# A change to a kernel

A Trainium2 kernel in Tile. Each change is traced through the code before it is run; then its result is given, and at the end why.

## The inputs

From the reference program:

~~~python
D_MODEL = 1024
BATCH = 1
SEQ = 128
DEPTH = 2
DEC_BATCH = 1
DEC_SEQ = 512
PAST_LEN = 128
GRID_W = 64
D_MIX = D_MODEL
LRU_W = D_MIX // 2
LRU_BLOCKS = 8
LRU_BW = LRU_W // LRU_BLOCKS
LRU_CONV = 4
LRU_C = 8.0
NA_HEADS = 4
NA_HD = 64
NA_W = NA_HEADS * NA_HD
NA_ROWS = 8
NA_COLS = 16
DF_HEADS = 4
DF_HD = 32
DF_VD = 2 * DF_HD
DF_QK_W = DF_HEADS * 2 * DF_HD
DF_V_W = DF_HEADS * DF_VD
D_IN = 2 * LRU_W + 3 * NA_W + 2 * DF_QK_W + DF_V_W
D_CAT = LRU_W + NA_W + DF_V_W
D_FF = 2816
FFN_CONV = 3
QBLOCK = 128
ROPE_BASE = 10000.0
EPS = 1e-6
NEG_INF = -1e30
N_MOD = 6
kernel_name = "hybrid_diffusion_prefix_trunk_step"
~~~

The reference program's inputs, by name, type and shape:

~~~text
x_prompt: float32 [1, 128, 1024]
x_sample: float32 [1, 512, 1024]
state_lru: float32 [1, 2, 2, 512]
cache_na_k: float32 [1, 2, 4, 128, 64]
cache_na_v: float32 [1, 2, 4, 128, 64]
cache_df_k: float32 [1, 2, 4, 2, 128, 32]
cache_df_v: float32 [1, 2, 4, 128, 64]
c: float32 [1, 1024]
c_ctx: float32 [1024]
ada_w: float32 [2, 1024, 6144]
ada_b: float32 [2, 6144]
norm_mix: float32 [2, 1024]
norm_ffn: float32 [2, 1024]
w_in: float32 [2, 1024, 2560]
lru_conv_w: float32 [2, 4, 512]
lru_conv_b: float32 [2, 512]
lru_wa: float32 [2, 2, 8, 64, 64]
lru_ba: float32 [2, 2, 512]
lru_wx: float32 [2, 2, 8, 64, 64]
lru_bx: float32 [2, 2, 512]
lru_lambda: float32 [2, 2, 512]
na_q_norm: float32 [2, 64]
na_k_norm: float32 [2, 64]
na_rpb: float32 [2, 4, 15, 31]
df_q_norm: float32 [2, 32]
df_k_norm: float32 [2, 32]
df_lambda: float32 [2, 4, 32]
df_subln: float32 [2, 64]
w_out: float32 [2, 1024, 1024]
ffn_up: float32 [2, 1024, 5632]
ffn_conv_w: float32 [2, 3, 5632]
ffn_conv_b: float32 [2, 5632]
ffn_down: float32 [2, 2816, 1024]
~~~

## The kernel

This version passes the check below. Parts that the changes do not touch are left out, as marked.

~~~python
import math
from contextlib import ExitStack, contextmanager
import numpy as np
import concourse.bass as bass
import concourse.tile as tile
from concourse import mybir
from concourse._compat import with_exitstack
F32 = mybir.dt.float32
FR = mybir.dt.float32r
I32 = mybir.dt.int32
AF = mybir.ActivationFunctionType
OP = mybir.AluOpType
AX = mybir.AxisListType
P = 128
D = 1024
KD = D // P
TP = 128
TS = 512
T = TP + TS
NT = T // P
HALF = ((0, 256), (256, 640))
SEG = ((0, 128, 1), (128, 640, 0))
HSEG = (((0, 128, 1), (128, 256, 0)), ((256, 640, 0),))
DEPTH = 2
D_IN = 2560
FF = 2816
EPS = 1e-6
NEG = -1e30
V_ADAB, V_NMIX, V_NFFN, V_CW, V_CB, V_BA, V_BX, V_LAM, V_ST = 0, 48, 56, 64, 80, 84, 92, 100, 108
V_SUB, V_GQ, V_GK, V_R1 = 116, 117, 118, 119
V_W0, V_W1, V_W2, V_FB, V_N = 119, 163, 207, 251, 295
C_ID, C_COS, C_SIN, C_MASK, C_N = 0, 128, 256, 384, 480
KOFF = (0, 8, 24, 32)
KTYPE = (0, 1, 1, 2)
def shape_constants():
# ... lines 36 to 50 left out
    for ty, (q0, k0) in enumerate(((0, 0), (16, 8), (48, 32))):
# ... lines 52 to 54 left out
    return c
def dram(ap, off, dims):
    return bass.AP(tensor=ap.tensor, offset=ap.offset + off, ap=[list(d) for d in dims])
@with_exitstack
def trunk_kernel(ctx: ExitStack, tc: tile.TileContext, A, O):
    nc = tc.nc
    PS = bass.MemoryType.PSUM
    const = ctx.enter_context(tc.tile_pool(name="const", bufs=1))
    tiny = ctx.enter_context(tc.tile_pool(name="tiny", bufs=4))
    gen = ctx.enter_context(tc.tile_pool(name="gen", bufs=8))
    rawp = ctx.enter_context(tc.tile_pool(name="rawp", bufs=2))
    ring = ctx.enter_context(tc.tile_pool(name="ring", bufs=4))
    hpool = ctx.enter_context(tc.tile_pool(name="hpool", bufs=1))
    xpool = ctx.enter_context(tc.tile_pool(name="xpool", bufs=1))
    scratch = ctx.enter_context(tc.tile_pool(name="scratch", bufs=1, space=bass.MemoryType.DRAM))
    ps_m = ctx.enter_context(tc.tile_pool(name="ps_m", bufs=3, space=PS))
    ps_s = ctx.enter_context(tc.tile_pool(name="ps_s", bufs=2, space=PS))
    ps_t = ctx.enter_context(tc.tile_pool(name="ps_t", bufs=2, space=PS))
    ps_a = ctx.enter_context(tc.tile_pool(name="ps_a", bufs=1, space=PS))
    def g_tile(w=T, dt=F32, name="g"):
        t = gen.tile([P, T], dt, tag="g", name=name)
        return t if w == T else t[:, :w]
    def pT_tile(w):
        return gen.tile([P, T], F32, tag="pT", name="pT", bufs=2)[:, :w]
    def raw_tile(name="raw"):
        return rawp.tile([P, 2048], F32, tag="raw", name=name)
    def m_tile():
        return ps_m.tile([P, 512], F32, tag="m", name="m")
    def o_tile():
        return ps_a.tile([P, 512], F32, tag="ada", name="o")
    def t_tile():
        return ps_t.tile([P, 512], F32, tag="t", name="t")
    def s_tile():
        return ps_s.tile([P, 512], F32, tag="s", name="s")
    def copy(eng, out, in_):
        if eng == "a":
            nc.scalar.activation(out, in_, AF.Copy)
        elif eng == "v":
            nc.vector.tensor_copy(out, in_)
        else:
            nc.gpsimd.tensor_copy(out, in_)
    def sub(out, a, b, eng=None):
        (eng or nc.vector).tensor_tensor(out, a, b, op=OP.subtract)
    def rsqrt(v, n, name="rs"):
        yi = tiny.tile([P, n], I32, tag=f"yi{n}", name=name, bufs=2)
        nc.vector.tensor_scalar(yi, v.bitcast(I32), -0.5, float(0x5F3759DF), op0=OP.mult, op1=OP.add)
        y = yi.bitcast(F32)
        w = tiny.tile([P, n], F32, tag=f"yw{n}", name=name + "w", bufs=2)
        for _ in range(3):
            nc.vector.scalar_tensor_tensor(w, y, -0.5, y, op0=OP.mult, op1=OP.mult)
            nc.vector.tensor_tensor(w, w, v, op=OP.mult)
            nc.vector.scalar_tensor_tensor(y, w, 1.5, y, op0=OP.add, op1=OP.mult)
        return y
    cst = const.tile([P, C_N], F32, name="cst")
    nc.sync.dma_start(cst, A["consts"])
    ident = cst[:, C_ID:C_ID + P]
    ones = const.tile([P, P], F32, name="ones")
    nc.vector.memset(ones, 1.0)
    vec = [const.tile([P, V_N], F32, name=f"vec{l}") for l in range(DEPTH)]
    cT = const.tile([P, KD, 32], F32, name="cT")
    mod = [const.tile([P, 48, 2], F32, name=f"mod{l}") for l in range(DEPTH)]
    scl = [const.tile([P, 2, KD, 2], F32, name=f"scl{l}") for l in range(DEPTH)]
    csp = const.tile([P, 2, 16], F32, name="csp")
    nlam = const.tile([P, DEPTH], F32, name="nlam")
    rope = [[None, None] for l in range(DEPTH)]
    gna = const.tile([P, DEPTH, 64], F32, name="gna")
    gdf = const.tile([P, DEPTH, 2, 32], F32, name="gdf")
    xt = xpool.tile([P, KD, T], F32, tag="xt", name="xt")
    xd = scratch.tile([DEPTH, P, KD, T], F32, name="xd")
    ssqt = const.tile([P, T], F32, name="ssq")
    ssq = [ssqt[:, lo:hi] for lo, hi in HALF]
    nstate = const.tile([P, DEPTH, 2, 4], F32, name="nstate")
    cin = g_tile(P, name="cin")
    nc.sync.dma_start(cin[0:8], dram(A["c"], 0, ((128, 8), (1, 128))))
    nc.sync.dma_start(cin[8:16], dram(A["c_ctx"], 0, ((128, 8), (1, 128))))
    h = [hpool.tile([P, KD, T], FR, tag=f"h{i}", name=f"pre{i}").bitcast(F32).rearrange("p k t -> p (k t)")
         for i in range(2)]
    xin = [h[0][:, t * D:t * D + D] for t in range(NT)]
    for t in range(NT):
        src = A["x_prompt"] if t == 0 else A["x_sample"]
        nc.sync.dma_start(xin[t], dram(src, max(t - 1, 0) * P * D, ((D, P), (1, D))))
    def rows_in(l, groups, at0):
        row = g_tile(P, name="vr")
        top = 0
        for at, src, off, n in groups:
            if n > 0:
                nc.sync.dma_start(row[at - at0:at - at0 + n], dram(A[src], off, ((128, n), (1, 128))))
            else:
                n = 1
                for h in range(2):
                    nc.sync.dma_start(row[at - at0:at - at0 + 1, h * 64:h * 64 + 64],
                                      dram(A[src], off, ((64, 1), (1, 64))))
            top = at - at0 + n
        return row, top, at0
    def rows_out(l, rows):
        row, n, at = rows
        pt = s_tile()
        nc.tensor.transpose(pt[:, :n], row[:n, :], ident[:n, :n])
        copy("v", vec[l][:, at:at + n], pt[:, :n])
    def vecs_a(l):
        return [rows_in(l, ((V_ADAB, "ada_b", l * 6144, 48), (V_NMIX, "norm_mix", l * D, 8),
                            (V_NFFN, "norm_ffn", l * D, 8)), 0)]
    def vecs_b(l):
        return [rows_in(l, ((V_CW, "lru_conv_w", l * 2048, 16), (V_CB, "lru_conv_b", l * 512, 4),
                            (V_BA, "lru_ba", l * 1024, 8), (V_BX, "lru_bx", l * 1024, 8),
                            (V_LAM, "lru_lambda", l * 1024, 8), (V_ST, "state_lru", l * 1024, 8),
                            (V_SUB, "df_subln", l * 64, 0), (V_GQ, "na_q_norm", l * 64, 0),
                            (V_GK, "na_k_norm", l * 64, 0)), V_CW),
                rows_in(l, ((V_W0, "ffn_conv_w", l * 6 * FF, 88),), V_W0),
                rows_in(l, ((V_W2, "ffn_conv_w", l * 6 * FF + 88 * 128, 44), (V_FB, "ffn_conv_b", l * 2 * FF, 44)), V_W2)]
    def ada_load(l, g, k, w):
        nc.sync.dma_start(w, dram(A["ada_w"], (l * D + k * P) * 6144 + g * 2048, ((6144, P), (1, 2048))))
        return w
    def ada_group(l, g, ws=None):
        acc = ps_a.tile([P, 512], F32, tag="ada", name="ada")
        for k in range(KD):
            w = ws[k] if ws else ada_load(l, g, k, raw_tile("adaw"))
            for q in range(4):
                nc.tensor.matmul(acc[32 * q:32 * q + 32], cT[:, k], w[:, q * 512:q * 512 + 512],
                                 start=(k == 0), stop=(k == KD - 1))
            yield
        row = g_tile(512, name="adar")
        copy("a", row, acc)
        pt = s_tile()
        for u in range(4):
            nc.tensor.transpose(pt[:, u * P:u * P + P], row[:, u * P:u * P + P], ident)
        o = mod[l][:, g * 16:g * 16 + 16, :]
        for s in range(2):
            nc.vector.tensor_tensor(
                o[:, :, s].rearrange("p (g u) -> p u g", u=4),
                pt.rearrange("p (u g c) -> p u g c", u=4, g=4)[:, :, :, s],
                vec[l][:, V_ADAB + g * 16:V_ADAB + g * 16 + 16].rearrange("p (g u) -> p u g", u=4), op=OP.add)
        if g in (0, 2):
            w = 0 if g == 0 else 1
            sc = mod[l][:, 8:16] if g == 0 else mod[l][:, 32:40]
            gv = vec[l][:, V_NMIX:V_NMIX + 8] if g == 0 else vec[l][:, V_NFFN:V_NFFN + 8]
            for s in range(2):
                nc.vector.scalar_tensor_tensor(scl[l][:, w, :, s], sc[:, :, s], 1.0, gv, op0=OP.add, op1=OP.mult)
    @contextmanager
    def later(n):
        tc.cur_priority += n
        yield
        tc.cur_priority -= n
    def finish(gens):
        for g in gens:
            for _ in g:
                pass
    rbs = [None, None]
    side = [None, None]
    def norm_stats(hf):
        lo, hi = HALF[hf]
        nb = (hi - lo) // P
        pt = t_tile()
        for b in range(nb):
            nc.tensor.matmul(pt[:, b:b + 1], ssq[hf][:, b * P:b * P + P], ones[:, 0:1], start=True, stop=True)
        v = tiny.tile([P, nb], F32, tag=f"nv{nb}", name="nv")
        nc.vector.tensor_scalar(v, pt[:, :nb], 1.0 / D, EPS, op0=OP.mult, op1=OP.add)
        r = rsqrt(v, nb, "nr")
        rbs[hf] = t_tile()
        for b in range(nb):
            dg = g_tile(P, name="dg")
            nc.vector.tensor_scalar(dg, ident, r[:, b:b + 1], None, op0=OP.mult)
            nc.tensor.matmul(rbs[hf][:, b * P:b * P + P], ones, dg, start=True, stop=True)
    def norm_apply(xt, l, which, hf, h, ks=range(KD)):
        lo, hi = HALF[hf]
        sh = 0 if which == 0 else 24
        for k in ks:
            x = g_tile(hi - lo, name="xn")
            rb = rbs[hf][:, :hi - lo]
            hk, lk = h[0][:, k, lo:hi], h[1][:, k, lo:hi]
            if hf == 0:
                nc.vector.tensor_tensor(x, xt[:, k, lo:hi], rb, op=OP.mult)
                for a, b, s in HSEG[hf]:
                    xs = x[:, a - lo:b - lo]
                    nc.scalar.activation(xs, xs, AF.Identity, bias=mod[l][:, sh + k, s:s + 1],
                                         scale=scl[l][:, which, k, s:s + 1])
                copy("va"[k % 2], hk, x)
                sub(lk, x, hk.bitcast(F32))
                continue
            bs = mod[l][:, sh + k, 0:1]
            nc.vector.scalar_tensor_tensor(x, xt[:, k, lo:hi], scl[l][:, which, k, 0:1], rb, op0=OP.mult, op1=OP.mult)
            if k % 4 == 2:
                nc.scalar.activation(x, x, AF.Identity, bias=bs)
                copy("a", hk, x)
                sub(lk, x, hk.bitcast(F32), nc.gpsimd)
            else:
                nc.scalar.activation(hk, x, AF.Identity, bias=bs)
                nc.vector.scalar_tensor_tensor(lk, x, bs, hk.bitcast(F32), op0=OP.add, op1=OP.subtract)
    def norm_half(xt, l, which, hf, h):
        norm_stats(hf)
        norm_apply(xt, l, which, hf, h)
    pt = t_tile()
    nc.tensor.transpose(pt[:, :16], cin[0:16, :], ident[:16, :16])
    nc.vector.memset(cT, 0.0)
    sg = tiny.tile([P, 16], F32, tag="sg", name="sg")
    nc.scalar.activation(sg, pt[:, :16], AF.Sigmoid)
    nc.vector.tensor_tensor(cT[:, :, 0:2].rearrange("p k s -> p s k"),
                            sg.rearrange("p (s k) -> p s k", s=2),
                            pt[:, :16].rearrange("p (s k) -> p s k", s=2), op=OP.mult)
    def lx_load(l):
        raws = []
        for jp in range(2):
            raw = raw_tile("lx").rearrange("p (j k c) -> p j k c", j=2, k=8)
            for jj in range(2):
                nc.sync.dma_start(raw[:, jj], dram(A["w_in"], l * D * D_IN + (jp * 2 + jj) * P,
                                                   ((D_IN, P), (P * D_IN, 8), (1, P))))
                raws.append(raw[:, jj])
        return raws
    early = vecs_a(0)
    with tc.tile_pool(name="pro", bufs=1) as pro:
        ws = [h[1][:, k * 2048:k * 2048 + 2048] for k in range(2)]
        ws += [pro.tile([P, 2048], F32, name=f"pro{k}") for k in range(2, KD)]
        for k in range(KD):
            ada_load(0, 0, k, ws[k])
        raws = lx_load(0)
        for r in early:
            rows_out(0, r)
        for t in range(NT):
            tok = slice(t * P, t * P + P)
            hf = 0 if t < 2 else 1
            sst = ssq[hf][:, t * P - HALF[hf][0]:(t + 1) * P - HALF[hf][0]]
            for q in range(2):
                pt = (m_tile, s_tile)[q]()
                for u in range(4):
                    nc.tensor.transpose(pt[:, u * P:u * P + P], xin[t][:, (q * 4 + u) * P:(q * 4 + u + 1) * P], ident)
                copy("av"[q], xt[:, q * 4:q * 4 + 4, tok], pt.rearrange("p (u c) -> p u c", u=4))
            for q in range(2):
                s = g_tile(512, name="sq")
                nc.scalar.activation(s.rearrange("p (u c) -> p u c", u=4), xt[:, q * 4:q * 4 + 4, tok], AF.Square)
                a = sst if q == 0 else g_tile(P, name="sa")
                nc.vector.reduce_sum(a, s.rearrange("p (u c) -> p c u", u=4), axis=AX.X)
            nc.vector.tensor_tensor(sst, sst, a, op=OP.add)
        for hf in range(2):
            norm_stats(hf)
        finish([ada_group(0, 0, ws)])
    vl = [vec[l][:, V_LAM:V_LAM + 8] for l in range(DEPTH)]
    def lru_consts(l):
        w = [tiny.tile([P, 8], F32, tag=f"sp{i}", name=f"sp{i}", bufs=1) for i in range(4)]
        ab, z, r, s = w
        nc.vector.scalar_tensor_tensor(ab, vl[l], -1.0, vl[l], op0=OP.mult, op1=OP.max)
        nc.scalar.activation(z, ab, AF.Exp, scale=-1.0)
        nc.vector.tensor_scalar(r, z, 2.0, None, op0=OP.add)
        nc.vector.reciprocal(r, r)
        nc.vector.tensor_tensor(z, z, r, op=OP.mult)
        nc.vector.tensor_tensor(r, z, z, op=OP.mult)
        nc.vector.tensor_scalar(s, r, 1.0 / 15, 1.0 / 13, op0=OP.mult, op1=OP.add)
        for k in (11, 9, 7, 5, 3, 1):
            nc.vector.tensor_tensor(s, s, r, op=OP.mult)
            nc.vector.tensor_scalar(s, s, 1.0 / k, None, op0=OP.add)
        nc.vector.tensor_tensor(s, s, z, op=OP.mult)
        nc.vector.tensor_scalar(ab, vl[l], -1.0, 0.0, op0=OP.mult, op1=OP.max)
        nc.vector.scalar_tensor_tensor(ab, s, 2.0, ab, op0=OP.mult, op1=OP.add)
        nc.vector.tensor_scalar(csp[:, 0, l * 8:l * 8 + 8], ab, 8.0, None, op0=OP.mult)
        nc.vector.tensor_scalar(csp[:, 1, l * 8:l * 8 + 8], ab, -8.0, None, op0=OP.mult)
    def attn_consts(l):
        lam_init = 0.8 - 0.6 * math.exp(-0.3 * l)
        lv = g_tile(128, name="lv")
        nc.sync.dma_start(lv, dram(A["df_lambda"], l * 128, ((0, P), (1, 128))))
        lv = lv.rearrange("p (a b d) -> p a b d", a=2, b=2)
        pr = g_tile(64, name="lp").rearrange("p (a d) -> p a d", a=2)
        nc.vector.tensor_tensor(pr, lv[:, :, 0], lv[:, :, 1], op=OP.mult)
        e = tiny.tile([P, 2], F32, tag="lam", name="lam", bufs=1)
        nc.vector.reduce_sum(e, pr, axis=AX.X)
        nc.scalar.activation(e, e, AF.Exp)
        sub(nlam[:, l:l + 1], e[:, 1:2], e[:, 0:1])
        nc.vector.tensor_scalar(nlam[:, l:l + 1], nlam[:, l:l + 1], -lam_init, None, op0=OP.add)
        nc.sync.dma_start(gna[:, l], dram(A["na_k_norm"], l * 64, ((0, P), (1, 64))))
        nc.sync.dma_start(gdf[:, l, 0], dram(A["df_q_norm"], l * 32, ((0, P), (1, 32))))
        nc.sync.dma_start(gdf[:, l, 1], dram(A["df_k_norm"], l * 32, ((0, P), (1, 32))))
        nc.vector.tensor_scalar(gdf[:, l, 0], gdf[:, l, 0], 32 ** -0.5, None, op0=OP.mult)
        nc.vector.tensor_scalar(vec[l][:, V_GQ:V_GQ + 1], vec[l][:, V_GQ:V_GQ + 1], 0.125, None, op0=OP.mult)
        cos = cst[:, C_COS:C_COS + P].rearrange("p (t f) -> p t f", t=4)
        sin = cst[:, C_SIN:C_SIN + P].rearrange("p (t a h f) -> p t a h f", t=4, a=2, h=2)
        for w in range(2):
            rope[l][w] = const.tile([P, 2, 4, 32], F32, tag=f"rope{w}", name=f"rope{l}{w}")
# ... lines 330 to 336 left out
    def unit(src, k, eng="a"):
        wh = ring.tile([P, 1024], FR, tag="wh", name="wh")
        wl = ring.tile([P, 1024], FR, tag="wl", name="wl")
        n = int(np.prod(src.shape[1:]))
        wh, wl = [w[:, :n].rearrange("p (k c) -> p k c", k=k) for w in (wh, wl)]
        copy(eng, wh, src)
        sub(wl, src, wh.bitcast(F32))
        return wh, wl
    def wsplit(raw, nk, ncol, by_k=False, eng="a"):
        raw = raw[:, :nk * ncol].rearrange("p (k c) -> p k c", k=nk)
        kk, cc = (nk // 2, ncol) if by_k else (nk, ncol // 2)
        parts = [unit(raw[:, i * kk:i * kk + kk] if by_k else raw[:, :, i * cc:i * cc + cc], kk, eng)
                 for i in range(2)]
        def get(k, c0, c1):
            i = k // kk if by_k else c0 // cc
            k, o = (k - i * kk, 0) if by_k else (k, i * cc)
            return tuple(w[:, k, c0 - o:c1 - o] for w in parts[i])
        return get
    def weights(src, off, row, nk, ncol, by_k=False, eng="a"):
        wl = raw_tile("w")
        nc.sync.dma_start(wl[:, :nk * ncol].rearrange("p (k c) -> p k c", k=nk),
                          dram(src, off, ((row, P), (P * row, nk), (1, ncol))))
        return wsplit(wl, nk, ncol, by_k, eng)
    def cols(x, k, lo, hi):
        if k is None:
            return x[:, 0, lo:hi], x[:, 1, lo:hi]
        return x[0][:, k, lo:hi], x[1][:, k, lo:hi]
    def mm3(out, pairs):
        n = len(pairs)
        for i, (st, mv) in enumerate(pairs):
            nc.tensor.matmul(out, st[0], mv[0], start=(i == 0), stop=False)
            nc.tensor.matmul(out, st[0], mv[1], start=False, stop=False)
            nc.tensor.matmul(out, st[1], mv[0], start=False, stop=(i == n - 1))
    def mm3_all(groups, ks):
        for k in ks:
            for out, st, mv in groups:
                a, b = st(k), mv(k)
                nc.tensor.matmul(out, a[0], b[0], start=(k == ks[0]), stop=False)
                nc.tensor.matmul(out, a[1], b[0], start=False, stop=False)
                nc.tensor.matmul(out, a[0], b[1], start=False, stop=(k == ks[-1]))
    def store_x(l, xt):
        for q in range(2):
            nc.sync.dma_start(xd[l, :, q * 4:q * 4 + 4, :], xt[:, q * 4:q * 4 + 4, :])
    def load_x(l):
        xt = xpool.tile([P, KD, T], F32, tag="xt", name="xt")
        for q in range(2):
            nc.sync.dma_start(xt[:, q * 4:q * 4 + 4, :], xd[l, :, q * 4:q * 4 + 4, :])
        return xt
    def write_out(xt, hf):
        for t in range(HALF[hf][0] // P, HALF[hf][1] // P):
            row = raw_tile("yo")[:, :D]
            for q in range(2):
                pt = m_tile()
                for u in range(4):
                    nc.tensor.transpose(pt[:, u * P:u * P + P], xt[:, q * 4 + u, t * P:t * P + P], ident)
                copy("av"[q], row[:, q * 512:q * 512 + 512], pt)
            dst = O["yp"] if t == 0 else O["ys"]
            nc.sync.dma_start(dram(dst, max(t - 1, 0) * P * D, ((D, P), (1, D))), row)
    def h_tiles():
        return [hpool.tile([P, KD, T], FR, tag=f"h{i}", name=f"h{i}") for i in range(2)]
    def accumulate(xt, l, gate, m, hf, ps, stats):
        lo, hi = HALF[hf]
        for a, b, s in HSEG[hf]:
            nc.vector.scalar_tensor_tensor(xt[:, m, a:b], ps[:, a - lo:b - lo], mod[l][:, gate + m, s:s + 1],
                                           xt[:, m, a:b], op0=OP.mult, op1=OP.add)
        if stats:
            if m == 1:
                side[hf] = g_tile(hi - lo, name="sp")
            q = ssq[hf] if m == 0 else side[hf] if m == 1 else g_tile(hi - lo, name="sq")
            nc.scalar.activation(q, xt[:, m, lo:hi], AF.Square)
            if m in (3, 5):
                nc.gpsimd.tensor_tensor(side[hf], side[hf], q, op=OP.add)
            elif m > 1:
                nc.vector.tensor_tensor(ssq[hf], ssq[hf], q, op=OP.add)
            if m == 6:
                nc.vector.tensor_tensor(ssq[hf], ssq[hf], side[hf], op=OP.add)
    def up_weights(l, i):
        raw = raw_tile("up")
        w3 = raw.rearrange("p (k c) -> p k c", k=8)
        for v in range(2):
            nc.sync.dma_start(w3[:, :, v * P:v * P + P], dram(A["ffn_up"], l * D * 2 * FF + v * FF + i * P,
                                                            ((2 * FF, P), (P * 2 * FF, 8), (1, P))))
        return wsplit(raw, 8, 256)
    def mixer(xt, l, h, mix, ada, pre):
# ... lines 421 to 424 left out
        def big(name, dt=F32):
            return mix.tile([P, 2, T], dt, tag="big", name=name, bufs=8)
        def zb(name, dt=F32):
            return mix.tile([P, 2, T], dt, tag="zb", name=name, bufs=3)
        def z_tile(name):
            return mix.tile([P, 256], F32, tag="z", name=name, bufs=2)
        def small(name):
            return tiny.tile([P, 1], F32, tag=name, name=name)
        def heads(x, nh):
            return x.rearrange("p (h d) -> p h d", h=nh)
        def flat(x):
            return x.rearrange("p a b -> p (a b)")
        glgs = [big(f"glg{i}") for i in range(2)]
        glg = [glgs[j // 2][:, j % 2] for j in range(4)]
        gw = ring.tile([P, 1024], F32, tag="wh", name="gw")
        gw = gw.rearrange("p (k n j) -> p k n j", k=2, n=8)
        for kd, src in enumerate((A["lru_wa"], A["lru_wx"])):
            for par in range(2):
                nc.sync.dma_start(gw[par * 64:par * 64 + 64, kd],
                                  dram(src, l * 65536 + par * 4096, ((64, 64), (8192, 8), (1, 64))))
        def feat_half(st, hf, use):
            lo, hi = HALF[hf]
            ps = m_tile()[:, :hi - lo]
            mm3(ps, [(st(k), cols(h, k, lo, hi)) for k in range(KD)])
            use(lo, hi, ps)
        def lx_halves(*jh):
            groups = []
            for j, hf in jh:
                lo, hi = HALF[hf]
                groups.append((m_tile()[:, :hi - lo], lambda k, j=j: tuple(w[:, k] for w in units[j]),
                               lambda k, lo=lo, hi=hi: cols(h, k, lo, hi)))
            mm3_all(groups, range(KD))
            for (j, hf), g in zip(jh, groups):
                copy("a", glg[j][:, HALF[hf][0]:HALF[hf][1]], g[0])
        tail = []
        def act(*args, **kw):
            i = nc.scalar.activation(*args, **kw)
            if tail:
                tc.add_manual_dep(i.ins, tail[-1].ins.name, mybir.DependencyInfo(
                    mybir.DependencyClass.NoSync, mybir.DependencyReason.DATA), reason="table order")
            tail.append(i)
        state = {}
        def lru_conv(j):
            lx = glg[j]
            xc = g_tile(name="xc")
            wc = lambda t: vec[l][:, V_CW + t * 4 + j:V_CW + t * 4 + j + 1]
            nc.scalar.activation(xc, lx, AF.Identity, bias=vec[l][:, V_CB + j:V_CB + j + 1], scale=wc(1))
            for t, sft in ((0, -1), (2, 1), (3, 2)):
                for a, b, _ in SEG:
                    oa, ob = max(a, a - sft), min(b, b - sft)
                    nc.vector.scalar_tensor_tensor(xc[:, oa:ob], lx[:, oa + sft:ob + sft], wc(t), xc[:, oa:ob],
                                                   op0=OP.mult, op1=OP.add)
            state[j] = xc
# ... lines 478 to 496 left out
        def lru_decay(j):
            r, i, th = state[j]
            for dr in range(2):
                ci = l * 8 + dr * 4 + j
                act(r[:, dr], r[:, dr], AF.Exp, scale=csp[:, 1, ci:ci + 1])
                q = g_tile(name="q")
                nc.vector.tensor_tensor(q, r[:, dr], r[:, dr], op=OP.mult)
                nc.vector.scalar_tensor_tensor(th[:, dr], q, 1.0, th[:, dr], op0=OP.add, op1=OP.mult)
# ... lines 505 to 523 left out
        def prep():
            if jobs:
                ready.append(jobs.pop(0)())
        def take():
            if not ready:
                prep()
            return ready.pop(0)
# ... lines 531 to 542 left out
        for jp in range(2):
# ... lines 544 to 552 left out
        naset = xpool.tile([P, KD * T], F32, tag="xt", name="naset")
        def part(at, *dims):
            n = int(np.prod(dims))
            names = "abcd"[:len(dims)]
            return naset[:, at:at + n].rearrange(f"p ({' '.join(names)}) -> p {' '.join(names)}",
                                                 **dict(zip(names[1:], dims[1:])))
# ... lines 559 to 567 left out
        dvc = mix.tile([P, 256], F32, name="dvc")
        dkp = mix.tile([P, 256], F32, name="dkp")
        nvd = scratch.tile([TS, 256], F32, name=f"nvd{l}")
        t2d = scratch.tile([60, 16, 48], F32, name=f"t2d{l}")
# ... lines 572 to 576 left out
        def cache(src, nh, hd):
            return dram(A[src], l * 32768, ((hd, P), (P * hd, nh), (1, hd)))
# ... lines 579 to 582 left out
        def tok_chunk(body):
            w = take()
            for t0, n in ((0, 2), (2, 2), (4, 1)):
                ps = m_tile()
                for t in range(t0, t0 + n):
                    c = (t - t0) * 256
                    mm3(ps[:, c:c + 256], [(cols(h, k, t * P, t * P + P), w(k, 0, 256)) for k in range(KD)])
                body(t0, n, ps[:, :n * 256])
                if t0 == 0:
                    prep()
                next(ada, None)
        def normed_chunk(nh, hd):
            z = flat(zb("z")).rearrange("p (t c) -> p t c", t=NT)
            v = tiny.tile([P, NT * nh], F32, tag=f"v{nh}", name="v", bufs=2)
            def body(t, n, ps):
                copy("a", flat(z[:, t:t + n]), ps)
                nc.scalar.activation(ps, ps, AF.Square)
                nc.vector.reduce_sum(v[:, t * nh:(t + n) * nh], heads(ps, n * nh), axis=AX.X)
# ... lines 601 to 606 left out
        def transpose2(z):
            pt = t_tile()
            for f in range(2):
                nc.tensor.transpose(pt[:, f * P:f * P + P], z[:, f * P:f * P + P], ident)
            return pt[:, :256]
        copy("v", kc, heads(transpose2(kcr), 2))
        def out_cache(name, x, nh, hd):
            nc.sync.dma_start(dram(O[name], l * 32768, ((hd, P), (P * hd, nh), (1, hd))), heads(x, nh))
        gq = vec[l][:, V_GQ:V_GQ + 1]
        gk = vec[l][:, V_GK:V_GK + 1]
        def na_q():
            z = normed_chunk(4, 64)
            for t in range(NT):
                pt = transpose2(z[:, t])
                if t == 0:
                    nc.scalar.activation(qp, heads(pt, 2), AF.Copy, scale=gq)
                    continue
                i = t - 1
                for f in range(2):
                    o = qb[:, f, :, 6 - 2 * i:8 - 2 * i, :][:, :, ::-1, ::-1].rearrange("p b r c -> p r b c")
                    nc.scalar.activation(o, pt[:, f * P:f * P + P].rearrange("p (r b c) -> p r b c", r=2, b=4),
                                         AF.Copy, scale=gq)
        def na_k():
            z = normed_chunk(4, 64)
            ko = z_tile("ko")
            nc.vector.tensor_tensor(heads(ko, 4), heads(z[:, 0], 4), gna[:, l][:, None, :].to_broadcast([P, 4, 64]),
                                    op=OP.mult)
            out_cache("nk", ko, 4, 64)
            for t in range(NT):
                nc.scalar.activation(kt[:, :, t * P:t * P + P], heads(transpose2(z[:, t]), 2), AF.Copy, scale=gk)
        def na_v(t0, n, ps):
            for t in range(t0, t0 + n):
                src = ps[:, (t - t0) * 256:(t - t0) * 256 + 256]
                if t == 0:
                    copy("a", vp, src)
                    out_cache("nv", vp, 4, 64)
                else:
                    v = z_tile("nv")
                    copy("a", v, src)
                    nc.sync.dma_start(nvd[(t - 1) * P:t * P, :], v)
# ... lines 647 to 666 left out
        def stack(src, lead):
            st = g_tile(512, FR, name="st").rearrange("p (h w d) -> p h w d", h=4, w=4)
            hi, lo = (st[:, :, 0::3], st[:, :, 1:3]) if lead else (st[:, :, 0::2], st[:, :, 1::2])
            src = heads(src, 4)[:, :, None].to_broadcast([P, 4, 2, 32])
            copy("a", hi, src)
            sub(lo, src, hi.bitcast(F32))
            pt = t_tile()
            for hc in range(4):
                nc.tensor.transpose(pt[:, hc * P:hc * P + P], st[:, hc].rearrange("p w d -> p (w d)").bitcast(F32),
                                    ident)
            return heads(pt, 4)
        def df_k():
# ... lines 679 to 690 left out
            return ks
        def df_v(t, n, ps):
            copy("a", flat(dv[:, t:t + n]), ps)
            if t == 0:
                out_cache("dv", dv[:, 0], 4, 64)
        def transposed(p, nch):
            pT = pT_tile(nch * P)
            for c0 in range(0, nch, 4):
                n = min(4, nch - c0)
                pt = t_tile()
                for c in range(n):
                    nc.tensor.transpose(pt[:, c * P:c * P + P], p[:, (c0 + c) * P:(c0 + c + 1) * P], ident)
                copy("a", pT[:, c0 * P:(c0 + n) * P], pt[:, :n * P])
            return pT
        def normalised(p, src, nm, sm, scale=1.0):
            nc.scalar.activation(p, src, AF.Exp, bias=nm, scale=scale, accum_out=sm)
            nc.vector.reciprocal(sm, sm)
            nc.vector.tensor_scalar(p, p, sm, None, op0=OP.mult)
# ... lines 709 to 774 left out
        r0s = [tiny.tile([P, NT, 2], F32, tag="r0", name="r0", bufs=2) for f in range(2)]
# ... lines 776 to 827 left out
        def df_norm(f):
            yt = yts[f]
            sq = g_tile(name="sq")
            nc.scalar.activation(sq, yt, AF.Square)
            v = tiny.tile([P, 10], F32, tag="yv", name="yv", bufs=2)
            nc.vector.reduce_sum(v, heads(sq, 10), axis=AX.X)
            nc.vector.tensor_scalar(v, v, 1.0 / 64, EPS, op0=OP.mult, op1=OP.add)
            rs = rsqrt(v, 10, "yr")
            nc.vector.tensor_scalar(rs, rs, 1.0 - lam_init, None, op0=OP.mult)
            nc.vector.tensor_tensor(heads(yt, 10), heads(yt, 10), rs[:, :, None].to_broadcast([P, 10, 64]), op=OP.mult)
        def df_cat(f):
            for b0, b1 in ((0, 4), (4, 5)):
                pt = t_tile()
                for b in range(b0, b1):
                    nc.tensor.transpose(pt[:, (b - b0) * P:(b - b0 + 1) * P], yts[f][:, b * P:b * P + P], ident)
                hi, lo = cols(catd, f, b0 * P, b1 * P)
                nc.scalar.activation(hi, pt[:, :(b1 - b0) * P], AF.Copy, scale=subln)
                nc.vector.scalar_tensor_tensor(lo, pt[:, :(b1 - b0) * P], subln, hi.bitcast(F32), op0=OP.mult,
                                               op1=OP.subtract)
        def df_run(f, es):
            for b in range(NT):
                nxt = df_scores(f, b + 1) if b + 1 < NT else df_scores(1, 0) if f == 0 else None
                df_values(f, b, es)
                es = nxt
                if f == 1 and b == 1:
                    df_norm(0)
            return es
        es = df_run(0, df_scores(0, 0))
        for jp in range(2):
# ... lines 857 to 867 left out
        for jp, src in ((2, yna), (0, glgs[0]), (1, glgs[1])):
# ... lines 869 to 878 left out
        xt = load_x(l)
        def out_parts(batch, w, src, ks, m0, stats, ps=m_tile):
            groups = []
            for mm, hf in batch:
                lo, hi = HALF[hf]
                groups.append((ps()[:, :hi - lo], lambda k, mm=mm: w(k, mm * P, mm * P + P),
                               lambda k, lo=lo, hi=hi: cols(src, k, lo, hi)))
            mm3_all(groups, ks)
            for (mm, hf), g in zip(batch, groups):
                accumulate(xt, l, 16, m0 + mm, hf, g[0], stats)
        ka = (4, 5, 0, 1, 2, 3)
        for cg in range(4):
            wa = take()
            if cg == 0:
                out_parts([(0, 0), (0, 1), (1, 1)], wa, cat, ka, 0, False)
                prep()
                out_parts([(1, 0)], wa, cat, ka, 0, False)
                continue
            for mm in range(2):
                if mm:
                    prep()
                for hf in range(2 if cg < 3 else 1):
                    out_parts([(mm, hf)], wa, cat, ka, cg * 2, False)
        w = take()
        for m in range(8):
            out_parts([(m, 0)], w, catd, range(2), 0, True)
        norm_stats(0)
        for mm in range(2):
            out_parts([(mm, 1)], wa, cat, ka, 6, False, s_tile)
        prep()
        h = h_tiles()
# ... lines 910 to 915 left out
    def ffn(xt, l, h, fp, ada, last, pre):
        def up_halves(*parts):
            groups = []
            for w, v, r, hf in parts:
                lo, hi = HALF[hf]
                groups.append((m_tile()[:, :hi - lo], lambda k, w=w, v=v: w(k, v * P, v * P + P),
                               lambda k, lo=lo, hi=hi: cols(h, k, lo, hi)))
            mm3_all(groups, range(KD))
            for (w, v, r, hf), g in zip(parts, groups):
                copy("a", r[:, HALF[hf][0]:HALF[hf][1]], g[0])
        def f_tile(name):
            return fp.tile([P, T], F32, tag="f", name=name, bufs=7)
        def up(i, ah, al, w, rs):
            us = []
            if rs and i == 0:
                up_halves(*[(w, v, rs[v], 1) for v in range(2)])
            for v in range(2):
                r = rs[v] if rs else f_tile("raw")
                if not rs:
                    up_halves((w, v, r, 0))
                if not rs or i:
                    up_halves((w, v, r, 1))
                m = v * 22 + i
                u = f_tile("u")
                nc.scalar.activation(u, r, AF.Identity, bias=vec[l][:, V_FB + m:V_FB + m + 1],
                                     scale=vec[l][:, V_W1 + m:V_W1 + m + 1])
                for vv, sft in ((V_W0, -1), (V_W2, 1)):
                    for a, b, _ in SEG:
                        oa, ob = max(a, a - sft), min(b, b - sft)
                        nc.vector.scalar_tensor_tensor(u[:, oa:ob], r[:, oa + sft:ob + sft], vec[l][:, vv + m:vv + m + 1],
                                                       u[:, oa:ob], op0=OP.mult, op1=OP.add)
                us.append(u)
            nc.scalar.activation(us[1], us[1], AF.Gelu_apprx_tanh)
            nc.vector.tensor_tensor(us[0], us[0], us[1], op=OP.mult)
            copy("a", ah, us[0])
            sub(al, us[0], ah.bitcast(F32))
        fd = l * FF * D
        for p0, n in ((0, 8), (8, 8), (16, 6)):
            act = []
            for i in range(n):
                a = [fp.tile([P, T], FR, tag=f"act{w}", name=f"act{w}", bufs=8) for w in range(2)]
                if p0 + i == 0:
                    early = [[f_tile("raw") for v in range(2)] for _ in pre]
                    first = [(w, v, rs[v], 0) for w, rs in zip(pre, early) for v in range(2)]
                    up_halves(*first[:3])
                    up_halves(first[3])
                if p0 + i < len(pre):
                    up(p0 + i, *a, pre[p0 + i], early[p0 + i])
                else:
                    up(p0 + i, *a, up_weights(l, p0 + i), None)
                act.append(a)
                next(ada, None)
            def down(k0, nk, cg, ncol):
                return weights(A["ffn_down"], fd + (p0 + k0) * P * D + cg * ncol, D, nk, ncol)
            def part(w, c0, k0, nk, m, hf, stats):
                lo, hi = HALF[hf]
                ps = m_tile()[:, :hi - lo]
                mm3(ps, [(w(k, c0, c0 + P), [x[:, lo:hi] for x in act[k0 + k]]) for k in range(nk)])
                accumulate(xt, l, 40, m, hf, ps, stats)
            if n == 8:
                for m in range(8):
                    w = down(0, 8, m // 2, 256) if m % 2 == 0 else w
                    for hf in range(2):
                        part(w, m % 2 * P, 0, 8, m, hf, False)
            else:
                w = down(0, 2, 0, 1024)
                for m in range(8):
                    for hf in range(2):
                        part(w, m * P, 0, 2, m, hf, False)
                w = [down(2, 4, cg, 512) for cg in range(2)]
                for hf in range(2):
                    for m in range(8):
                        part(w[m // 4], m % 4 * P, 2, 4, m, hf, not last)
                        if hf and not last:
                            norm_apply(xt, l + 1, 0, 0, hn, [m])
                    if last:
                        write_out(xt, hf)
                    elif hf == 0:
                        finish([ada])
                        norm_stats(0)
                        raws = lx_load(l + 1)
                        hn = h_tiles()
                    else:
                        nxt = [unit(raws[j], 8) for j in range(3)], raws[3]
                        norm_half(xt, l + 1, 0, 1, hn)
        return (None, None) if last else (hn, nxt)
    def chain(*gens):
        for g in gens:
            yield from g
    h = h_tiles()
    units = [unit(raws[j], 8) for j in range(3)]
    norm_apply(xt, 0, 0, 0, h)
    norm_apply(xt, 0, 0, 1, h)
    pre = units, raws[3]
    for r in vecs_b(0):
        rows_out(0, r)
    lru_consts(0)
    for l in range(DEPTH):
        last = l + 1 == DEPTH
        ada = chain(ada_group(l, 1), ada_group(l, 2))
        with tc.tile_pool(name="mix", bufs=1) as mix:
            xt, h, pre = mixer(xt, l, h, mix, ada, pre)
        if not last:
            for r in vecs_a(l + 1) + vecs_b(l + 1):
                rows_out(l + 1, r)
            lru_consts(l + 1)
        ada = iter(()) if last else ada_group(l + 1, 0)
        with tc.tile_pool(name="ffn", bufs=1) as fp:
            h, pre = ffn(xt, l, h, fp, ada, last, pre)
    for l in range(DEPTH):
        for dr in range(2):
            nc.sync.dma_start(dram(O["st"], l * 1024 + dr * 512, ((1, P), (128, 4))), nstate[:, l, dr])
_INS = ["x_prompt", "x_sample", "state_lru", "cache_na_k", "cache_na_v", "cache_df_k", "cache_df_v", "c", "c_ctx",
        "ada_w", "ada_b", "norm_mix", "norm_ffn", "w_in", "lru_conv_w", "lru_conv_b", "lru_wa", "lru_ba", "lru_wx",
        "lru_bx", "lru_lambda", "na_q_norm", "na_k_norm", "na_rpb", "df_q_norm", "df_k_norm", "df_lambda", "df_subln",
        "w_out", "ffn_up", "ffn_conv_w", "ffn_conv_b", "ffn_down"]
_OUTS = [("yp", (1, 128, 1024)), ("ys", (1, 512, 1024)), ("st", (1, 2, 2, 512)), ("nk", (1, 2, 4, 128, 64)),
         ("nv", (1, 2, 4, 128, 64)), ("dk", (1, 2, 4, 2, 128, 32)), ("dv", (1, 2, 4, 128, 64))]
def kernel(**inputs):
    import concourse.bacc as _bacc
    from concourse.bass_utils import run_bass_kernel_spmd as _run
    nc = _bacc.Bacc("TRN2", target_bir_lowering=False, num_devices=1)
    arrays, ins, outs = {}, {}, {}
    data = {n: inputs[n] for n in _INS}
    data["consts"] = shape_constants()
    for name, a in data.items():
        a = np.ascontiguousarray(a)
        arrays[f"in_{name}_dram"] = a
        ins[name] = nc.dram_tensor(f"in_{name}_dram", a.shape, mybir.dt.from_np(a.dtype), kind="ExternalInput").ap()
    for i, (name, shape) in enumerate(_OUTS):
        outs[name] = nc.dram_tensor(f"out_{i}_dram", shape, F32, kind="ExternalOutput").ap()
# ... lines 1047 to 1051 left out
~~~

## The check

Each version is built for the chip and then run in the instruction-level simulator with its race detector on. The run must end, and the outputs must be finite and agree with the reference within bounds. A version can fail by a data race, a semaphore race, a deadlock, NaN or inf, wrong values, a read of memory that it has not written, or a refusal by the build. The simulator fills memory that was never written with NaN and refuses most reads of bytes that still belong to an earlier tile. Tile gives a tile its slot at its first write; tiles of one tag take their slots in the order in which the code first writes them, while other ready work may be reordered; a deadlock over slots is found when the kernel is built.

## Change 1, to the kernel above

~~~diff
--- before.py
+++ after.py
@@ -165,10 +165,10 @@
     def ada_load(l, g, k, w):
         nc.sync.dma_start(w, dram(A["ada_w"], (l * D + k * P) * 6144 + g * 2048, ((6144, P), (1, 2048))))
         return w
-    def ada_group(l, g, ws=None):
+    def ada_group(l, g):
         acc = ps_a.tile([P, 512], F32, tag="ada", name="ada")
         for k in range(KD):
-            w = ws[k] if ws else ada_load(l, g, k, raw_tile("adaw"))
+            w = ada_load(l, g, k, raw_tile("adaw"))
             for q in range(4):
                 nc.tensor.matmul(acc[32 * q:32 * q + 32], cT[:, k], w[:, q * 512:q * 512 + 512],
                                  start=(k == 0), stop=(k == KD - 1))
@@ -185,11 +185,30 @@
                 pt.rearrange("p (u g c) -> p u g c", u=4, g=4)[:, :, :, s],
                 vec[l][:, V_ADAB + g * 16:V_ADAB + g * 16 + 16].rearrange("p (g u) -> p u g", u=4), op=OP.add)
         if g in (0, 2):
-            w = 0 if g == 0 else 1
-            sc = mod[l][:, 8:16] if g == 0 else mod[l][:, 32:40]
-            gv = vec[l][:, V_NMIX:V_NMIX + 8] if g == 0 else vec[l][:, V_NFFN:V_NFFN + 8]
-            for s in range(2):
-                nc.vector.scalar_tensor_tensor(scl[l][:, w, :, s], sc[:, :, s], 1.0, gv, op0=OP.add, op1=OP.mult)
+            ada_scale(l, g // 2, 0, KD)
+    def ada_scale(l, w, k0, k1):
+        sc = mod[l][:, 8 + 24 * w + k0:8 + 24 * w + k1]
+        at = V_NFFN if w else V_NMIX
+        for s in range(2):
+            nc.vector.scalar_tensor_tensor(scl[l][:, w, k0:k1, s], sc[:, :, s], 1.0, vec[l][:, at + k0:at + k1],
+                                           op0=OP.add, op1=OP.mult)
+    def ada_first(half, ws):
+        acc = o_tile() if half == 0 else m_tile()
+        for k in range(KD):
+            for v in range(2):
+                nc.tensor.matmul(acc[32 * v:32 * v + 32], cT[:, k], ws[k][:, half, v], start=(k == 0),
+                                 stop=(k == KD - 1))
+        row = g_tile(512, name="adar")[:64]
+        copy("a", row, acc[:64])
+        pt = s_tile()[:, :256]
+        for u in range(4):
+            nc.tensor.transpose(pt[:, u * 64:u * 64 + 64], row[:, u * P:u * P + P], ident[:64, :64])
+        for s in range(2):
+            for v in range(2):
+                at = v * 8 + half * 4
+                nc.vector.tensor_tensor(mod[0][:, at:at + 4, s], pt.rearrange("p (u v c) -> p u v c", u=4, v=2)[:, :, v, s],
+                                        vec[0][:, V_ADAB + at:V_ADAB + at + 4], op=OP.add)
+        ada_scale(0, 0, half * 4, half * 4 + 4)
     @contextmanager
     def later(n):
         tc.cur_priority += n
@@ -251,9 +270,9 @@
     nc.vector.tensor_tensor(cT[:, :, 0:2].rearrange("p k s -> p s k"),
                             sg.rearrange("p (s k) -> p s k", s=2),
                             pt[:, :16].rearrange("p (s k) -> p s k", s=2), op=OP.mult)
-    def lx_load(l):
+    def lx_load(l, pairs=range(2)):
         raws = []
-        for jp in range(2):
+        for jp in pairs:
             raw = raw_tile("lx").rearrange("p (j k c) -> p j k c", j=2, k=8)
             for jj in range(2):
                 nc.sync.dma_start(raw[:, jj], dram(A["w_in"], l * D * D_IN + (jp * 2 + jj) * P,
@@ -264,9 +283,14 @@
     with tc.tile_pool(name="pro", bufs=1) as pro:
         ws = [h[1][:, k * 2048:k * 2048 + 2048] for k in range(2)]
         ws += [pro.tile([P, 2048], F32, name=f"pro{k}") for k in range(2, KD)]
-        for k in range(KD):
-            ada_load(0, 0, k, ws[k])
-        raws = lx_load(0)
+        ws = [w.rearrange("p (h v c) -> p h v c", h=2, v=2) for w in ws]
+        for half in range(2):
+            for k in range(KD):
+                nc.sync.dma_start(ws[k][:, half], dram(A["ada_w"], k * P * 6144 + half * 512,
+                                                       ((6144, P), (1024, 2), (1, 512))))
+            if half == 0:
+                raws = lx_load(0, [0])
+        raws += lx_load(0, [1])
         for r in early:
             rows_out(0, r)
         for t in range(NT):
@@ -286,7 +310,8 @@
             nc.vector.tensor_tensor(sst, sst, a, op=OP.add)
         for hf in range(2):
             norm_stats(hf)
-        finish([ada_group(0, 0, ws)])
+        for half in range(2):
+            ada_first(half, ws)
     vl = [vec[l][:, V_LAM:V_LAM + 8] for l in range(DEPTH)]
     def lru_consts(l):
         w = [tiny.tile([P, 8], F32, tag=f"sp{i}", name=f"sp{i}", bufs=1) for i in range(4)]
@@ -382,16 +407,15 @@
         for q in range(2):
             nc.sync.dma_start(xt[:, q * 4:q * 4 + 4, :], xd[l, :, q * 4:q * 4 + 4, :])
         return xt
-    def write_out(xt, hf):
+    def write_out(xt, hf, q):
         for t in range(HALF[hf][0] // P, HALF[hf][1] // P):
-            row = raw_tile("yo")[:, :D]
-            for q in range(2):
-                pt = m_tile()
-                for u in range(4):
-                    nc.tensor.transpose(pt[:, u * P:u * P + P], xt[:, q * 4 + u, t * P:t * P + P], ident)
-                copy("av"[q], row[:, q * 512:q * 512 + 512], pt)
+            pt = t_tile()
+            for u in range(4):
+                nc.tensor.transpose(pt[:, u * P:u * P + P], xt[:, q * 4 + u, t * P:t * P + P], ident)
+            row = g_tile(512, name="yo")
+            copy("av"[t % 2], row, pt)
             dst = O["yp"] if t == 0 else O["ys"]
-            nc.sync.dma_start(dram(dst, max(t - 1, 0) * P * D, ((D, P), (1, D))), row)
+            nc.sync.dma_start(dram(dst, max(t - 1, 0) * P * D + q * 512, ((D, P), (1, 512))), row)
     def h_tiles():
         return [hpool.tile([P, KD, T], FR, tag=f"h{i}", name=f"h{i}") for i in range(2)]
     def accumulate(xt, l, gate, m, hf, ps, stats):
@@ -950,6 +974,7 @@
             copy("a", ah, us[0])
             sub(al, us[0], ah.bitcast(F32))
         fd = l * FF * D
+        banks = [m_tile, m_tile, s_tile, m_tile, s_tile]
         for p0, n in ((0, 8), (8, 8), (16, 6)):
             act = []
             for i in range(n):
@@ -967,30 +992,38 @@
                 next(ada, None)
             def down(k0, nk, cg, ncol):
                 return weights(A["ffn_down"], fd + (p0 + k0) * P * D + cg * ncol, D, nk, ncol)
-            def part(w, c0, k0, nk, m, hf, stats):
-                lo, hi = HALF[hf]
-                ps = m_tile()[:, :hi - lo]
-                mm3(ps, [(w(k, c0, c0 + P), [x[:, lo:hi] for x in act[k0 + k]]) for k in range(nk)])
-                accumulate(xt, l, 40, m, hf, ps, stats)
+            def parts(batch, w, k0, nk, stats):
+                groups = []
+                for m, c0, hf in batch:
+                    lo, hi = HALF[hf]
+                    banks.append(banks.pop(0))
+                    groups.append((banks[-1]()[:, :hi - lo], lambda k, c0=c0: w(k, c0, c0 + P),
+                                   lambda k, lo=lo, hi=hi: [x[:, lo:hi] for x in act[k0 + k]]))
+                mm3_all(groups, range(nk))
+                for (m, c0, hf), g in zip(batch, groups):
+                    accumulate(xt, l, 40, m, hf, g[0], stats)
             if n == 8:
-                for m in range(8):
-                    w = down(0, 8, m // 2, 256) if m % 2 == 0 else w
-                    for hf in range(2):
-                        part(w, m % 2 * P, 0, 8, m, hf, False)
+                for m in range(0, 8, 2):
+                    w = down(0, 8, m // 2, 256)
+                    batch = [(m, 0, 0), (m, 0, 1), (m + 1, P, 1), (m + 1, P, 0)]
+                    for b in ([batch[:3], batch[3:]] if m == 0 else [[x] for x in batch]):
+                        parts(b, w, 0, 8, False)
             else:
                 w = down(0, 2, 0, 1024)
                 for m in range(8):
                     for hf in range(2):
-                        part(w, m * P, 0, 2, m, hf, False)
+                        parts([(m, m * P, hf)], w, 0, 2, False)
                 w = [down(2, 4, cg, 512) for cg in range(2)]
-                for hf in range(2):
+                for hf in (1, 0) if last else (0, 1):
                     for m in range(8):
-                        part(w[m // 4], m % 4 * P, 2, 4, m, hf, not last)
+                        parts([(m, m % 4 * P, hf)], w[m // 4], 2, 4, not last)
+                        if last and m % 4 == 3:
+                            write_out(xt, hf, m // 4)
                         if hf and not last:
                             norm_apply(xt, l + 1, 0, 0, hn, [m])
                     if last:
-                        write_out(xt, hf)
-                    elif hf == 0:
+                        continue
+                    if hf == 0:
                         finish([ada])
                         norm_stats(0)
                         raws = lx_load(l + 1)
@@ -1015,6 +1048,8 @@
         ada = chain(ada_group(l, 1), ada_group(l, 2))
         with tc.tile_pool(name="mix", bufs=1) as mix:
             xt, h, pre = mixer(xt, l, h, mix, ada, pre)
+        for dr in range(2):
+            nc.sync.dma_start(dram(O["st"], l * 1024 + dr * 512, ((1, P), (128, 4))), nstate[:, l, dr])
         if not last:
             for r in vecs_a(l + 1) + vecs_b(l + 1):
                 rows_out(l + 1, r)
@@ -1022,9 +1057,6 @@
         ada = iter(()) if last else ada_group(l + 1, 0)
         with tc.tile_pool(name="ffn", bufs=1) as fp:
             h, pre = ffn(xt, l, h, fp, ada, last, pre)
-    for l in range(DEPTH):
-        for dr in range(2):
-            nc.sync.dma_start(dram(O["st"], l * 1024 + dr * 512, ((1, P), (128, 4))), nstate[:, l, dr])
 _INS = ["x_prompt", "x_sample", "state_lru", "cache_na_k", "cache_na_v", "cache_df_k", "cache_df_v", "c", "c_ctx",
         "ada_w", "ada_b", "norm_mix", "norm_ffn", "w_in", "lru_conv_w", "lru_conv_b", "lru_wa", "lru_ba", "lru_wx",
         "lru_bx", "lru_lambda", "na_q_norm", "na_k_norm", "na_rpb", "df_q_norm", "df_k_norm", "df_lambda", "df_subln",
~~~

### Trace

1. The diff by hunk.
- `ada_group` loses `ws` and always loads into tag "raw".
- The scale code moves to `ada_scale`. The new `ada_first` uses PSUM tags "ada", "m", "s", gen tag "g", `mod[0][0:16]` and `scl[0]`.
- `lx_load` takes `pairs`.
- The prologue views `ws` as (h, v, c), issues 16 DMAs, and places the two "lx" raw tiles between and after them.
- `ada_first(0)` and `ada_first(1)` replace `ada_group(0, 0, ws)`.
- `write_out` handles one 512-column half `q`, using tags "t" and "g".
- `banks` rotates tags "m" and "s", `parts` replaces `part`, and the last layer runs hf (1, 0).
- The `st` stores move inside the layer loop.

2. Does the new `ada_w` load place the right columns? The source offset is `k*P*6144 + half*512`, with dims (6144,128), (1024,2), (1,512). So `ws[k][:, half, v]` holds columns v*1024 + half*512 to +512. The pairs (half, v) = (0,0), (0,1), (1,0), (1,1) give columns 0, 1024, 512, 1536, which together cover 0..2047. In SBUF each half is a contiguous 1024 elements, and the two DMAs into one tile are disjoint. Both sides hold 128×1024 float32, so there is no cast on the sync queue.

3. Does `ada_first` accumulate cleanly? `acc[32*v:32*v+32]` uses quadrants 0 and 1 of one bank, each with `start=(k == 0)`. The Trainium skill, "PSUM — Partial Sum Buffer", states that a first matmul clears the bits only on the quadrants it writes, and that groups in different quadrants of a bank are independent. So the start of v=1 leaves v=0's bits alone. Both groups read K=128 partitions from 0, so they differ in column tile only. The output is 512 fp32 columns, one bank. `cT` is memset and filled before use, so all 32 rows are defined. `copy("a", row, acc[:64])` reads exactly the 64 written partitions.

4. Are the transposes and indices right? The input `row[:, u*P:u*P+P]` is [64,128] and the identity is [64,64]. The output is [128,64] at column u*64, filling 0..255, which is all of `pt`. Column u*64 + v*32 + c matches `(u v c)` with c=32. The feature is v*1024 + half*512 + u*128 + p, so the chunk is v*8 + half*4 + u = `at + u`. For half 0, `at` is 0 and 8. For half 1, it is 4 and 12. All of `mod[0][0:16]` is written for both s. The add has one PSUM input and one SBUF input on VectorE, which is legal. `vec[0][:, 0:64]` comes from `rows_out(0, r)` earlier in the block.

5. Does `ada_scale` read written data? `ada_scale(0, 0, 0, 4)` reads `mod[0][8:12]`, just written with at=8, and `vec[56-8=48:52]`. Half 1 reads `mod[0][12:16]` and `vec[52:56]`. From `ada_group`, g=0 gives w=0 with mod 8:16 and V_NMIX. g=2 gives w=1 with 8+24=32:40 and V_NFFN. Both equal the removed expressions.

6. Slots in the prologue. Tag "t" has 2 slots, both held by `rbs[0]` and `rbs[1]` until `norm_apply`, which needs `scl[0]`. `ada_first` takes no "t" tile, so no cycle forms there. Its "ada" tile is released by the copy. The earlier "m" and "s" tiles are released by the `xt` copies, which depend on the `xin` loads and on `ident`. Tag "raw" has 2 slots for the two `lx_load` tiles, and `raws` keeps the order j=0..3. The two "adar" tiles follow `dg` tiles whose matmuls do not need `mod`.

7. `parts` against `part`. `mm3_all` issues hi·hi, lo·hi and hi·lo for each k, the same three products as `mm3` in a different order. `ks[0]` and `ks[-1]` work on `range(nk)`. The moving operand is a list [hi, lo] cut to lo:hi. For m=0 the batch covers (0,h0), (0,h1), (1,h1), then (1,h0). Columns c0 = 0 and 128 belong to the weight group m//2, as before. In `wsplit(raw, 8, 256)`, cc=128, so each c0 selects one unit. The lambdas run inside the call, before `w` or `act` is rebound.

8. Can the rotation exhaust a PSUM tag? `banks.append(banks.pop(0))` followed by `banks[-1]()` yields m, m, s, m, s, repeating with period 5. Passes p0=0 and p0=8 make 16 allocations each. The three-group batch falls at positions 0..2 for p0=0, giving m, m, s. For p0=8 it falls at positions 16..18, which are 1..3 modulo 5, giving m, s, m. Each asks for at most 2 of 3 "m" slots and 1 of 2 "s" slots. The interleaved groups are separate live tiles, so they use separate banks and one start cannot clear another group's bits. Every group is released by `accumulate`, which needs `mod[l][40:48]` from the mixer's `ada` chain.

9. Does anything else hold "s" across these passes? In layer 0 the `ada` generator has 8 yields, consumed by i=0..7 of p0=0. The ninth `next`, at i=0 of p0=8, runs the tail. That tail takes one `s_tile` and releases it through the `mod[1]` adds, which need only `vec[1]`, written before `ffn`. The tail lies between the two down passes in program order, so each tag's release chain points backwards. The mixer's last lines (910 to 915) are left out.

10. Statistics and order in layer 0. `(1, 0) if last else (0, 1)` gives (0, 1) there. Stats run m=0..7 in order within each half. `hn` is bound at the end of hf=0, before the hf=1 trips read it.

11. Is `write_out` early? In the last layer, column block m becomes final at the last `parts` call for (m, hf), after the p0=0, p0=8 and two-k passes. At m=3, q=0 reads `xt[:, 0:4]`, which is final for this half. At m=7, q=1 reads blocks 4..7. For hf=1, t runs 2..4, giving `ys` row offsets 128, 256 and 384. For hf=0, t=0 goes to `yp` and t=1 to `ys` row 0. The destination adds q*512 with width 512, so ten disjoint stores cover both outputs. `pt` and `row` are fully written before they are read.

12. The new tags in `write_out`. The "t" slots were last held by `rbs` tiles, whose readers produce `h` for the up projection, so they finish before the down pass. Each new "t" tile is freed by its copy, and each "g" row by its DMA. With stats false, `side` is not allocated, so the 8 "g" slots turn over freely. Dropping the "raw" allocation only removes slot waits on tag "raw".

13. The moved `st` stores read `nstate[:, l, dr]` right after `mixer(l)`. The writer is not in the printed lines, since `lru_scan` is left out. No printed line outside the mixer writes `nstate`, and it sits in the `const` pool, which outlives "mix". The slice read is that of the layer just traced, and the DRAM offsets are unchanged. No pool grows, and PSUM stays at 3+2+2+1 = 8 banks.

14. Weighing. No step found a wrong index, an unwritten read or a slot cycle. The riskiest new access is the interleaved three-group accumulation on rotating tags. It is closed by `banks[-1]()` handing out a separate tile per group within the slot counts of step 8. Next comes the early `write_out`, closed by `m % 4 == 3`. The forecast is a pass.

Verdict before the run: it passes the check (chance of passing: 86 in 100).

### Result

The version passed the check.

## Why change 1 passed

A near version deadlocked:

~~~text
DeadlockException: Deadlock detected!
Tile naset_1029 (needed by I-1030, InstMemset from kernel.py::591) is waiting for a slot of tag 'xt' of pool 'xpool' (bufs=1); all of that tag's slots are held by xt_105.
Tile t_345 (needed by I-346, InstMatmult from kernel.py::199) is waiting for a slot of tag 't' (without tag= or offset=, a tile's tag is its name) of pool 'ps_t' (bufs=2); all of that tag's slots are held by t_280, t_305.
Tile wh_761 (needed by I-763, InstTensorCopy from kernel.py::93) is waiting for a slot of tag 'wh' (without tag= or offset=, a tile's tag is its name) of pool 'ring' (bufs=4); all of that tag's slots are held by gw_532, wh_378, wh_382, wh_386.
[cut]
~~~

From that version to this one:

~~~diff
--- before.py
+++ after.py
@@ -194,5 +194,5 @@
                                            op0=OP.add, op1=OP.mult)
     def ada_first(half, ws):
-        acc = o_tile() if half == 0 else t_tile()
+        acc = o_tile() if half == 0 else m_tile()
         for k in range(KD):
             for v in range(2):
~~~

The tightest spot was the PSUM tag of the second `ada_first` accumulator. `ps_t` has `bufs=2`, and after both `norm_stats` calls `rbs[0]` and `rbs[1]` hold both "t" slots until `norm_apply` has read them.

The near version had `acc = o_tile() if half == 0 else t_tile()`. Its message shows the matmul tile `t_345` waiting on `t_280` and `t_305`, the two `rbs` tiles, the two "t" tiles still held before `ada_first`, whose matmul is line 199. Neither could be freed:
- The readers of `rbs[1]` take `scl[l][:, which, k, 0:1]`, and k=4..7 comes from `ada_first(1)` itself.
- The readers of `rbs[0]` need no `scl`, but they write "xn" tiles of tag "g". Tiles of one tag are first written in code order, so they queue behind half 1's "adar" row, a copy of the waiting `acc`.

`naset_1029` and `wh_761` likely wait downstream, behind `norm_apply` and `h`. The build found this cycle, so no program was produced.

The deciding rule is that a tile must not wait for a slot whose holders are released only by its own result. It follows from the code's `bufs` and the check's slot rules, and the message confirms it.

`else m_tile()` keeps it right. Tag "m" has 3 slots, and its earlier prologue tiles are freed by the `xt` copies, which do not depend on `mod` or `scl`. A chip run was not run.

The trace in hindsight. Step 6 decided it: both "t" slots are held by `rbs`, and `ada_first` takes no "t" tile. Its reason was incomplete for `rbs[0]`, whose reader `tensor_tensor(x, xt[:, k, lo:hi], rb, ...)` reads no `scl`; that link runs through the "g" write order. It also credited every earlier "s" tile to the `xt` copies, while the one taken in `rows_out` is freed by the copy into `vec[0]`. Step 14 ranked the `banks` rotation as riskiest, while the near version failed at step 6's tag.

Steps 9, 12 and 13 rested on left-out lines: the mixer's end, the last readers of `rbs`, and the writer of `nstate`. The pass settles these for the simulator: no slot cycle, and `nstate[:, l, dr]` is written before the moved store.

To carry over. When a change gives a new accumulator a PSUM tag, list the tiles that hold that tag's slots at that point. Check that their last readers wait neither on the new result nor, through the write order of another tag, behind it.
